# A change to a kernel

A Trainium2 kernel in raw Bass. Each change is traced through the code before it is run; then its result is given, and at the end why.

## The inputs

From the reference program:

~~~python
D_MODEL = 1024
BATCH = 1
SEQ = 1024
DEPTH = 1
POOL_WINDOWS = (2, 4, 8, 16)
POOL_GROUPS = len(POOL_WINDOWS)
POOL_WIDTH = D_MODEL // 2
POOL_GROUP_DIM = POOL_WIDTH // POOL_GROUPS
HEAD_DIM = 64
ATTN_WIDTH = D_MODEL // 2
N_HEADS = ATTN_WIDTH // HEAD_DIM
Q_BLOCK = 128
N_BRANCHES = 2
D_FF = ((8 * D_MODEL + 3 * 256 - 1) // (3 * 256)) * 256
RMS_EPS = 1e-6
IN_SPLITS = (POOL_WIDTH, ATTN_WIDTH, ATTN_WIDTH, ATTN_WIDTH, N_HEADS, D_MODEL, D_MODEL)
IN_WIDTH = sum(IN_SPLITS)
kernel_name = "hybrid_pool_fox_gated_block"
_drawn_inputs = setup_inputs
def setup_inputs(seed: int = 0) -> dict:
    key = jax.random.key(seed)
    ks = jax.random.split(key, 16)
    f32 = jnp.float32
    n = lambda k, shape, fan_in: jax.random.normal(k, shape, f32) * (fan_in ** -0.5)
    return {
        "x": jax.random.normal(ks[0], (BATCH, SEQ, D_MODEL), f32),
        "norm1_g": 1.0 + 0.02 * jax.random.normal(ks[1], (DEPTH, D_MODEL), f32),
        "w_in": n(ks[2], (DEPTH, D_MODEL, IN_WIDTH), D_MODEL),
        "b_forget": 2.0 + 0.5 * jax.random.normal(ks[3], (DEPTH, N_HEADS), f32),
        "pool_mix": n(ks[4], (DEPTH, POOL_GROUPS, POOL_GROUP_DIM, POOL_GROUP_DIM), POOL_GROUP_DIM),
        "pool_scale": 1.0 + 0.1 * jax.random.normal(ks[5], (DEPTH, POOL_WIDTH), f32),
        "w_pool_out": n(ks[6], (DEPTH, POOL_WIDTH, D_MODEL), POOL_WIDTH),
        "w_attn_out": n(ks[7], (DEPTH, ATTN_WIDTH, D_MODEL), ATTN_WIDTH),
        "w_out": n(ks[8], (DEPTH, D_MODEL, D_MODEL), D_MODEL),
        "norm2_g": 1.0 + 0.02 * jax.random.normal(ks[9], (DEPTH, D_MODEL), f32),
        "w_ffn_gate": n(ks[10], (DEPTH, D_MODEL, D_FF), D_MODEL),
        "w_ffn_up": n(ks[11], (DEPTH, D_MODEL, D_FF), D_MODEL),
        "w_ffn_down": n(ks[12], (DEPTH, D_FF, D_MODEL), D_FF),
        "norm_f_g": 1.0 + 0.02 * jax.random.normal(ks[13], (D_MODEL,), f32),
    }
def setup_inputs(seed=0):
    import zlib
    import numpy as np
    out = dict(_drawn_inputs(seed))
    spreads = {}
    factors = {'norm1_g': 4.346, 'norm2_g': 4.239, 'norm_f_g': 2.742}
    for name, (base, spread) in spreads.items():
        noise = np.random.default_rng([zlib.crc32(name.encode()), seed]).standard_normal(out[name].shape)
        drawn = base * np.exp(spread * noise) if base else spread * noise
        out[name] = __import__('jax').numpy.asarray(drawn.astype(out[name].dtype))
    for name, factor in factors.items():
        out[name] = (out[name] * factor).astype(out[name].dtype)
    return out
~~~

## The kernel

This version passes the check below. Parts that the changes do not touch are left out, as marked.

~~~python
import concourse.bass as bass
from concourse import mybir
from contextlib import ExitStack
P = 128
S = 1024
D = 1024
NT = S // P
KD = D // P
HALF = 512
BW = 512
NH = 8
DH = 64
NG = 4
DFF = 2816
KF = DFF // P
# ... lines 16 to 22 left out
VH = VF // 2
C_U3 = 14
C_GATE = C_U3 + 1
C_OUT = C_GATE + 3 * KD
C_FFN = C_OUT + 2 * KD
C_DOWN = C_FFN + 2 * KF
C_END = C_DOWN + 2 * KF
# ... lines 30 to 41 left out
def wait(eng, sem, value):
    if not isinstance(value, int) or value > 0:
        eng.wait_ge(sem, value)
def qk_units(p, n):
    return n + 1 if isinstance(p, int) and p == 0 else 6 * p - 1 + n
def fill_units(p, n, last):
    return 4 + 6 * 3 + n - 4 if last else 6 * p + 4 + n
def hybrid_block(nc, x, norm1_g, w_in, b_forget, pool_mix, pool_scale, w_pool_out, w_attn_out,
# ... lines 50 to 69 left out
    ctx = ExitStack()
    with ctx:
        base = -(-nc.sbuf_base // 32) * 32
        slab_words = (nc.sbuf_usable_end - base) // 4 // 8 * 8 - 16
        ctx.enter_context(nc.sbuf_tensor("slab", [P, slab_words], f32))
        end = base + slab_words * 4
        at = [base]
        def place(name, shape, dt=f32):
            n = 4
            for d in shape[1:]:
                n *= d
            t = nc.alloc_sbuf_tensor_at(name, shape, dt, offset=at[0])
            at[0] += -(-n // 32) * 32
            assert at[0] <= end, (name, at[0] - end)
            return t
        w_raw = [place(f"w_raw{i}", [P, 1024]) for i in range(2)]
        w_hi = [place(f"w_hi{i}", [P, 1024], f32r) for i in range(2)]
        w_lo = [place(f"w_lo{i}", [P, 1024], f32r) for i in range(2)]
        after_ring = at[0]
        w_end_hi = place("w_end_hi", [P, 1024], f32r)
        w_end_lo = place("w_end_lo", [P, 1024], f32r)
        at[0] = after_ring
        h_hi = place("h_hi", [P, KD, S], f32r)
        h_lo = place("h_lo", [P, KD, S], f32r)
        gain_at = at[0]
        u_st = place("u_st", [P, S])
        at[0] = gain_at
        gain = place("gain", [P, D])
        ident = place("ident", [P, P])
        ident_r = place("ident_r", [P, P], f32r)
        mask_f = place("mask_f", [P, P])
        mask_r = place("mask_r", [P, P], f32r)
        tri = place("tri", [P, P])
        ones = place("ones", [P, P])
        neg_half = place("neg_half", [P, 1])
        ssq = place("ssq", [P, 24])
        var = place("var", [P, 24])
        rstd = place("rstd", [P, 24])
        negmax = [place(f"negmax{i}", [P, 1]) for i in range(2)]
        rowsum = [place(f"rowsum{i}", [P, 1]) for i in range(2)]
# ... lines 110 to 112 left out
        phase = at[0]
        v_raw = place("v_raw", [P, NT, BW])
        after_v = at[0]
# ... lines 116 to 130 left out
        at[0] = after_v
# ... lines 132 to 145 left out
        at[0] = phase
# ... lines 147 to 150 left out
        after_branches = at[0]
# ... lines 152 to 157 left out
        pool_lo = [place(f"pool_lo{i}", [P, S], f32r) for i in range(2)]
        mix_raw = place("mix_raw", [P, NG, P])
        mix_hi = place("mix_hi", [P, NG, P], f32r)
        mix_lo = place("mix_lo", [P, NG, P], f32r)
        sig_p = place("sig_p", [P, S])
        sig_a = place("sig_a", [P, S])
        at_sig = at[0] - 2 * 4 * S
        at[0] = after_branches
        merged = place("merged", [P, KD, S])
        after_merged = at[0]
        at[0] = phase
        x2 = place("x2", [P, NT, D])
        xn2 = place("xn2", [P, NT, D])
        assert at[0] <= after_branches
        at[0] = after_merged
        le_hi = [place(f"le_hi{i}", [P, HALF], f32r) for i in range(2)]
        le_lo = [place(f"le_lo{i}", [P, HALF], f32r) for i in range(2)]
        junk_e = place("junk_e", [P, D])
        assert at[0] <= at_sig
        at[0] = phase
        prod = place("prod", [P, KF, S])
        after_prod = at[0]
        sig_g = [place(f"sig_g{i}", [P, HALF]) for i in range(2)]
        silu = [place(f"silu{i}", [P, HALF]) for i in range(2)]
        at[0] = after_prod
        lg_hi = [place(f"lg_hi{i}", [P, HALF], f32r) for i in range(2)]
        lg_lo = [place(f"lg_lo{i}", [P, HALF], f32r) for i in range(2)]
        y = place("y", [P, 4, D])
        y_out = [place(f"y_out{i}", [P, D]) for i in range(2)]
        junk_g = place("junk_g", [P, D])
        ps = ctx.enter_context(nc.psum_tensor("ps", [P, 8, HALF], f32))
        ps_flat = ps[:].rearrange("p b n -> p (b n)")
        def sem(name):
            return ctx.enter_context(nc.semaphore(name))
        s_wraw = [sem(f"s_wraw{i}") for i in range(2)]
        s_whi, s_wlo = sem("s_whi"), sem("s_wlo")
        s_gain = sem("s_gain")
        s_const = sem("s_const")
        s_cid = sem("s_cid")
        s_x = [sem(f"s_x{i}") for i in range(2)]
        s_wv = [sem(f"s_wv{i}") for i in range(4)]
        s_wvhi, s_wvlo = sem("s_wvhi"), sem("s_wvlo")
        s_fb = sem("s_fb")
        s_sq, s_var, s_rstd = sem("s_sq"), sem("s_var"), sem("s_rstd")
        s_xn = sem("s_xn")
        s_tp = sem("s_tp")
        s_hshi, s_hthi = sem("s_hshi"), sem("s_hthi")
        s_hslo, s_htlo = sem("s_hslo"), sem("s_htlo")
# ... lines 206 to 230 left out
        s_sgp, s_sga, s_mul, s_mrg = sem("s_sgp"), sem("s_sga"), sem("s_mul"), sem("s_mrg")
        s_lhi, s_llo = sem("s_lhi"), sem("s_llo")
        s_kused, s_tile = sem("s_kused"), sem("s_tile")
        s_add = sem("s_add")
        s_xr = [sem(f"s_xr{i}") for i in range(2)]
        s_x2st = sem("s_x2st")
        s_xn2, s_tp2, s_h2hi, s_h2lo = sem("s_xn2"), sem("s_tp2"), sem("s_h2hi"), sem("s_h2lo")
# ... lines 238 to 243 left out
        def _(sp):
# ... lines 245 to 356 left out
            for n in range(2 * KD):
                rows_chunk(C_OUT + n, 0, wout_d, n % KD)
# ... lines 359 to 365 left out
                if 3 <= n < 3 + NT:
                    sp.dma_start(x2[:, n - 3, :], x_d[n - 3]).then_inc(s_xr[(n - 3) // 4], 16)
            load_cols(C_FFN, 0, wgate_d, 0)
            load_cols(C_FFN + 1, 0, wup_d, 0)
            for t in range(NT):
                wait(sp, s_add, 2 * (t + 1))
                sp.dma_start(x2_d[t], x2[:, t, :]).then_inc(s_x2st, 16)
            with sp.Fori(1, KF) as m:
                load_cols(C_FFN, 2 * m, wgate_d, m * P)
                load_cols(C_FFN + 1, 2 * m, wup_d, m * P)
            wait(sp, s_xn2, NT)
            sp.dma_start(gain[:], norm_f_g.partition_broadcast(P)).then_inc(s_gain, 16)
            def down_chunks(j0, j1, hh):
                with sp.Fori(j0, j1) as j:
                    for u in range(2):
                        rows_chunk(C_DOWN + KF * hh + u, 2 * j, wdown_d, 2 * j + u)
            down_chunks(0, KF // 2 - 3, 0)
            wait(sp, s_x2st, 16 * NT)
            wait(sp, s_prod, 2 * KF)
            for tt in range(4):
                sp.dma_start(y[:, tt, :], x2_d[tt]).then_inc(s_yld, 16)
            down_chunks(KF // 2 - 3, KF // 2, 0)
            down_chunks(0, KF // 2, 1)
            wait(sp, s_out[0], 16 * 4)
            wait(sp, s_out[1], 16 * 4)
        @block.gpsimd
        def _(pool):
            g = nc.gpsimd
            def w_low(c, dc=0, width=1024):
                end = c in (C_FFN - 1, C_END - 1)
                hi, lo = (w_end_hi, w_end_lo) if end else (w_hi[c % 2], w_lo[c % 2])
                wait(pool, s_whi, c + 1 + dc)
                g.tensor_tensor(lo[:, 0:width], w_raw[c % 2][:, 0:width], hi[:, 0:width].bitcast(f32),
                                ALU.subtract).then_inc(s_wlo, 1)
            def inv_root(n, col):
                wait(pool, s_var, n + 1)
                g.tensor_tensor(rstd[:, bass.ds(col, 1)], var[:, bass.ds(col, 1)], neg_half[:],
                                ALU.pow).then_inc(s_rstd, 1)
            g.memset(neg_half[:], -0.5).then_inc(s_cid, 1)
            g.memset(ident[:], 0.0).then_inc(s_cid, 1)
            pool.wait_ge(s_cid, 2)
            g.affine_select(out=ident[:], in_=ident[:], compare_op=ALU.not_equal, fill=1.0, base=0,
                            pattern=[[-1, P]], channel_multiplier=1).then_inc(s_const, 1)
            inv_root(0, 0)
            inv_root(1, 1)
            g.memset(mask_f[:], 0.0).then_inc(s_cid, 1)
            g.memset(tri[:], 1.0).then_inc(s_cid, 1)
            g.memset(ones[:], 1.0).then_inc(s_const, 1)
            g.memset(f_one[:], 1.0).then_inc(s_const, 1)
# ... lines 415 to 424 left out
            w_low(0)
            w_low(1)
            def stack_low(p, e):
# ... lines 428 to 430 left out
                if not isinstance(p, int) or 2 * p + e > 1:
# ... lines 432 to 447 left out
            w_low(2)
            stack_low(0, 0)
            w_low(3)
            wait(pool, s_wlo, 4)
            def attention(p, last):
                stack_low(p, 1)
                v_low(p, 1)
                if not last:
                    w_low(4, 4 * p, 512)
                    w_low(5, 4 * p, 512)
                    stack_low(p + 1, 0)
                    v_low(p + 1, 0)
                    w_low(6, 4 * p)
                    w_low(7, 4 * p)
                    wait(pool, s_wlo, 4 * p + 8)
                else:
                    for c in range(C_GATE + 1, C_GATE + 4):
                        w_low(c)
# ... lines 466 to 472 left out
                wait(pool, s_ahi, n + 1)
                g.tensor_tensor(a_lo[:, n, :], a_raw[n % 2][:], a_hi[:, n, :].bitcast(f32),
                                ALU.subtract).then_inc(s_alo, 1)
            for n in range(NG):
                a_low(n)
                if n == 1:
                    w_low(C_GATE + 4)
            for c in range(C_GATE + 5, C_GATE + 8):
                w_low(c)
            with pool.Fori(1, KD // 2) as j:
                for i in range(6):
                    w_low(C_GATE + 2 + i, 6 * j)
            for c in range(C_OUT + 2, C_FFN):
                w_low(c)
# ... lines 487 to 495 stand in the diff
            w_low(C_DOWN + 2)
            w_low(C_DOWN + 3)
            with pool.Fori(0, KF // 2 - 1) as j:
                w_low(C_DOWN + 4, 2 * j)
                w_low(C_DOWN + 5, 2 * j)
            for n in range(4):
                w_low(C_DOWN + KF + 2 + n)
                inv_root(16 + n, 16 + n)
            with pool.Fori(0, (KF - 6) // 2 - 1) as j:
                w_low(C_DOWN + KF + 6, 2 * j)
                w_low(C_DOWN + KF + 7, 2 * j)
            w_low(C_END - 2)
            w_low(C_END - 1)
            for n in range(4, 8):
                inv_root(16 + n, 16 + n)
        @block.scalar
        def _(act):
            a = nc.scalar
            def w_high(c, dc=0, width=1024):
                wait(act, s_wraw[c % 2], 32 * (c // 2 + 1) + 16 * dc)
                hi = w_end_hi if c in (C_FFN - 1, C_END - 1) else w_hi[c % 2]
                a.activation(hi[:, 0:width], w_raw[c % 2][:, 0:width], ACT.Copy).then_inc(s_whi, 1)
            def square(j, u):
                wait(act, s_x[u], 16 * (j + 1))
                wait(act, s_tp, 2 * (2 * j + u - 1))
                a.activation(xn[u][:], xt[u][:], ACT.Square,
                             accum_out=ssq[:, bass.ds(2 * j + u, 1)]).then_inc(s_sq, 1)
            def high_h(j, u):
                t = 2 * j + u
                wait(act, s_v, t - 1)
                for b in range(2):
                    wait(act, s_tp, 2 * t + b + 1)
                    src = ps[:, 2 * u + b, :].rearrange("p (k n) -> p k n", n=P)
                    a.activation(hs_hi[u][:, 4 * b:4 * b + 4, :], src, ACT.Copy).then_inc(s_hshi, 1)
                    a.activation(h_hi[:, 4 * b:4 * b + 4, bass.ds(t * P, P)], src, ACT.Copy).then_inc(s_hthi, 1)
            def evac_v(j, u):
                t = 2 * j + u
                wait(act, s_v, t + 1)
                a.activation(v_raw[:, bass.ds(t, 1), 0:VH],
                             ps[:, 4 + 2 * u, 0:VH].rearrange("p (o n) -> p o n", o=1),
# ... lines 536 to 553 left out
            w_high(0)
            w_high(1)
# ... lines 556 to 562 left out
            def evac_qk(p, n, bank):
                wait(act, s_pj, qk_units(p, n))
                dst = (q_raw, k_raw)[n // 2]
                a.activation(dst[:, HALF * (n % 2):HALF * (n % 2) + HALF], ps[:, bank, :], ACT.Copy,
                             scale=(DH ** -0.5 if n < 2 else 1.0)).then_inc(s_pjev, 1)
            def evac_u(p, n, last):
# ... lines 569 to 572 left out
                a.activation(dst[:, HALF * (n % 2):HALF * (n % 2) + HALF], ps[:, 7, :],
# ... lines 574 to 599 left out
            def evac_t(p, s):
# ... lines 601 to 603 left out
                for r in range(ROUNDS[s]):
                    n = min(4, i + 1 - 4 * r)
                    wait(act, s_th, RPAIR * p + RSUM[s] + r + 1)
                    a.activation(pt_hi[:, 4 * r:4 * r + n, (i % 4) * P:(i % 4) * P + P],
                                 ps[:, 4, 0:n * P].rearrange("p (k n) -> p k n", n=P),
                                 ACT.Copy).then_inc(s_evh, 1)
            def evac_pv(p, g4):
                wait(act, s_pv, 4 * p + g4 + 1)
                wait(act, s_pvev, 4 * p + g4)
                a.activation(pv_tmp[:], ps[DH:2 * DH, 6, :], ACT.Copy).then_inc(s_pvt, 1)
            def f_high(b):
                act.wait_ge(s_frow, b + 1)
                a.activation(f_hi[:, 0, HALF * b:HALF * b + HALF].bitcast(f32r),
                             ps[0:NH, 1 + b, :], ACT.Copy).then_inc(s_fhi, 1)
# ... lines 618 to 624 left out
            w_high(2)
# ... lines 626 to 631 left out
            w_high(3)
# ... lines 633 to 636 left out
            def attention(p, last):
                for s in range(16):
# ... lines 639 to 644 left out
                    unit, _, until = (FILL_LAST if last else FILL).get(s, (0, 0, 0))
# ... lines 646 to 653 left out
                    if unit == 3:
                        w_high(5, 4 * p, 512)
# ... lines 656 to 660 left out
                    if last:
                        if unit in (5, 7, 9):
                            w_high(C_GATE + (unit - 3) // 2)
                        continue
                    if unit == 1:
                        w_high(4, 4 * p, 512)
                    if unit == 5:
                        w_high(6, 4 * p)
                        w_high(7, 4 * p)
# ... lines 670 to 679 left out
            for src, dst, done in ((q_raw, sig_p, s_sgp), (k_raw, sig_a, s_sga)):
                for b in range(2):
                    h = slice(HALF * b, HALF * b + HALF)
                    a.activation(dst[:, h], src[:, h], ACT.Sigmoid).then_inc(done, 1)
# ... lines 684 to 692 left out
            def pp_high(n):
                g = NG - 1 - n
                for b in range(2):
                    wait(act, s_mix, 2 * n + b + 1)
                    a.activation(pp_hi[:, g, HALF * b:HALF * b + HALF], ps[:, 6 - 2 * (n % 2) + b, :], ACT.Copy,
                                 scale=pscale[:, g:g + 1]).then_inc(s_pph, 1)
            def sigmoids(m, i):
                s_in, s_done, dst, bank = ((s_gp, s_sgp, sig_p, 0), (s_ga, s_sga, sig_a, 2))[i]
                for b in range(2):
                    wait(act, s_in, 2 * m + b - 1)
                    if b == 0:
                        wait(act, s_mrg, m)
                    a.activation(dst[:, HALF * b:HALF * b + HALF], ps[:, bank + b, :],
                                 ACT.Sigmoid).then_inc(s_done, 1)
            def gates(j, u):
                m, c = 2 * j + u, C_GATE + 3 * u
                for i in range(2):
                    sigmoids(m, i)
                    w_high(c + 2 + i, 6 * j)
                wait(act, s_ay, 2 * m + 2)
                w_high(c + 4, 6 * j)
# ... lines 714 to 717 left out
            w_high(C_GATE + 4)
# ... lines 719 to 724 left out
            w_high(C_GATE + 5)
# ... lines 726 to 729 left out
            w_high(C_GATE + 6)
# ... lines 731 to 733 left out
            w_high(C_GATE + 7)
# ... lines 735 to 737 left out
            def left_high(n, src, k, hh, dst):
                a.activation(dst[n % 2][:], src[:, k, HALF * hh:HALF * hh + HALF] if isinstance(k, int)
                             else src[:, bass.ds(k, 1), HALF * hh:HALF * hh + HALF].rearrange("p o n -> p (o n)"),
                             ACT.Copy).then_inc(s_lhi, 1)
            def norm_square(n, src, junk):
                wait(act, s_sq, n)
                a.activation(junk[:], src, ACT.Square, accum_out=ssq[:, n:n + 1]).then_inc(s_sq, 1)
            act.wait_ge(s_mrg, 2)
            left_high(0, merged, 0, 0, le_hi)
            left_high(1, merged, 1, 0, le_hi)
            for n in range(2 * KD - 2):
                if n == KD - 1:
                    wait(act, s_tile, 4)
                else:
                    wait(act, s_kused, n + 1 - n // KD)
                wait(act, s_mrg, min(n + 3, KD))
                left_high(n + 2, merged, (n + 2) % KD, (n + 2) // KD, le_hi)
                if n < 2 * KD - 3:
                    w_high(C_OUT + 2 + n)
                if n == 2 * KD - 4:
                    w_high(C_FFN - 1)
                if n in (8, 9, 10, 11):
                    wait(act, s_add, 2 * (n - 7))
                    norm_square(n, x2[:, n - 8, :], junk_e)
            def h2_high(t):
# ... lines 763 to 779 stand in the diff
                a.activation(sig_g[b][:], ps[:, 4 - 4 * (m % 2) + b, :], ACT.Sigmoid).then_inc(s_sig, 1)
            def ffn(m, dm, first=False):
                for b in range(2):
                    ffn_gate(m, dm, b, 0)
                    if first and b == 0:
                        for t in range(6, 8):
                            h2_high(t)
                w_high(C_FFN + 2 + 2 * m, 2 * dm)
                wait(act, s_fu, 2 * m + 2 * dm + 2)
                w_high(C_FFN + 3 + 2 * m, 2 * dm)
            ffn(0, 0, True)
            ffn(1, 0)
            with act.Fori(1, KF // 2) as j:
                ffn(0, 2 * j)
                ffn(1, 2 * j)
# ... lines 795 to 798 left out
            def down(n, dn, hh, k):
                wait(act, s_kused, used0 + n + 1 - hh + dn)
                left_high(n, prod, k, hh, lg_hi)
                w_high(C_DOWN + 2 + n, dn)
# ... lines 803 to 807 left out
            w_high(C_DOWN + KF)
            wait(act, s_tile, 8 + 4)
            left_high(1, prod, 1, 1, lg_hi)
            w_high(C_DOWN + KF + 1)
# ... lines 812 to 814 left out
            for i in range(6):
                down(KF + i, 0, 1, 2 + i)
                if i < 4:
                    wait(act, s_add, 16 + 2 * (i + 1))
                    norm_square(16 + i, y[:, i, :], junk_g)
# ... lines 820 to 826 left out
            w_high(C_END - 1)
            wait(act, s_kused, used0 + 2 * KF - 3)
            left_high(1, prod, KF - 1, 1, lg_hi)
            for t in range(4):
                wait(act, s_add, 16 + 2 * (5 + t))
                norm_square(20 + t, y[:, t, :], junk_g)
# ... lines 833 to 836 left out
        def _(dve):
            v = nc.vector
            def variance(n):
                wait(dve, s_sq, n + 1)
                v.tensor_scalar(var[:, bass.ds(n, 1)], ssq[:, bass.ds(n, 1)], 1.0 / D, EPS,
                                ALU.mult, ALU.add).then_inc(s_var, 1)
            def normalise(n, dst, src, done):
                wait(dve, s_rstd, n + 1)
                v.scalar_tensor_tensor(dst, src, rstd[:, bass.ds(n, 1)], gain[:],
                                       ALU.mult, ALU.mult).then_inc(done, 1)
            def norm_x(j, u):
                variance(2 * j + u)
                wait(dve, s_tp, 2 * (2 * j + u - 1))
                normalise(2 * j + u, xn[u][:], xt[u][:], s_xn)
            def low_h(j, u):
                t = 2 * j + u
                wait(dve, s_v, t - 1)
                for b in range(2):
                    wait(dve, s_hshi, 2 * t + b + 1)
                    wait(dve, s_hthi, 2 * t + b + 1)
                    v.tensor_tensor(hs_lo[u][:, 4 * b:4 * b + 4, :],
                                    ps[:, 2 * u + b, :].rearrange("p (k n) -> p k n", n=P),
# ... lines 859 to 861 left out
                v.tensor_copy(h_lo[:, :, bass.ds(t * P, P)], hs_lo[u][:].bitcast(f32)).then_inc(s_htlo, 1)
            def evac_v(j, u):
                t = 2 * j + u
                wait(dve, s_v, t + 1)
                v.tensor_copy(v_raw[:, bass.ds(t, 1), VH:BW],
                              ps[:, 5 + 2 * u, 0:BW - VH].rearrange("p (o n) -> p o n", o=1))
                v.tensor_copy(fz[:, bass.ds(t, 1), :],
                              ps[:, 5 + 2 * u, BW - VH:VH].rearrange("p (o n) -> p o n", o=1)).then_inc(s_vev_d, 1)
# ... lines 870 to 905 left out
            v.tensor_copy(fa[:], ps[:, 0, 0:NT * NH].rearrange("p (t h) -> p t h", h=NH)).then_inc(s_fz, 1)
            for b in range(2):
                dve.wait_ge(s_fhi, 2 * b + 2)
                dst = f_hi[:, 1, HALF * b:HALF * b + HALF]
                v.tensor_tensor(dst.bitcast(f32r), ps[0:NH, 1 + b, :], f_hi[:, 0, HALF * b:HALF * b + HALF],
# ... lines 911 to 946 left out
            def evac_t(p, s):
# ... lines 948 to 950 left out
                for r in range(ROUNDS[s]):
                    n = min(4, i + 1 - 4 * r)
                    wait(dve, s_tl, RPAIR * p + RSUM[s] + r + 1)
                    v.tensor_copy(pt_lo[:, 4 * r:4 * r + n, (i % 4) * P:(i % 4) * P + P],
                                  ps[:, 5, 0:n * P].rearrange("p (k n) -> p k n", n=P)).then_inc(s_evl, 1)
            def evac_pv(p, g4):
                wait(dve, s_pvt, 4 * p + g4 + 1)
                wait(dve, s_atst[g4 % 2], 16 * (2 * p + g4 // 2))
                v.tensor_tensor(at_st[g4 % 2][:], ps[0:DH, 6, :], pv_tmp[:], ALU.add).then_inc(s_pvev, 1)
# ... lines 960 to 993 left out
            def chain(ins):
                link[0] += 1
                ins.then_inc(s_dve, 1)
                dve.wait_ge(s_dve, link[0])
            def pp_low(n):
                g = NG - 1 - n
                for b in range(2):
                    wait(dve, s_pph, 2 * n + b + 1)
                    v.scalar_tensor_tensor(pp_lo[:, g, HALF * b:HALF * b + HALF],
                                           ps[:, 6 - 2 * (n % 2) + b, :], pscale[:, g:g + 1],
# ... lines 1004 to 1039 left out
            def merge(j):
                for u in range(2):
                    m = 2 * j + u
                    for s_in, s_gate, sig, bank in ((s_py, s_sgp, sig_p, 4), (s_ay, s_sga, sig_a, 6)):
                        for b in range(2):
# ... lines 1045 to 1047 left out
                            v.tensor_tensor(sig[:, h], ps[:, bank + b, :], sig[:, h], ALU.mult).then_inc(s_mul, 1)
                    wait(dve, s_mul, 4 * m + 4)
                    v.tensor_tensor(merged[:, bass.ds(m, 1), :],
                                    sig_p[:].rearrange("p (o n) -> p o n", o=1),
                                    sig_a[:].rearrange("p (o n) -> p o n", o=1), ALU.add).then_inc(s_mrg, 1)
            merge(0)
            with dve.Fori(1, KD // 2) as j:
                merge(j)
            def left_low(n, src, k, hh, hi, lo):
                s_ap = (src[:, k, HALF * hh:HALF * hh + HALF] if isinstance(k, int)
                        else src[:, bass.ds(k, 1), HALF * hh:HALF * hh + HALF].rearrange("p o n -> p (o n)"))
                v.tensor_tensor(lo[n % 2][:], s_ap, hi[n % 2][:].bitcast(f32), ALU.subtract).then_inc(s_llo, 1)
            def add_tile(t, n, dst):
                wait(dve, s_tile, n + 1)
                for f in range(2):
                    d = dst[:, HALF * f:HALF * f + HALF]
                    v.tensor_tensor(d, ps[:, 2 * (t % 4) + f, :], d, ALU.add).then_inc(s_add, 1)
            def h2_low(t):
                for b in range(2):
# ... lines 1067 to 1073 stand in the diff
            for n in range(2 * KD):
                dve.wait_ge(s_lhi, n + 1)
                left_low(n, merged, n % KD, n // KD, le_hi, le_lo)
                if n == KD:
                    dve.wait_ge(s_xr[0], 64)
                    dve.wait_ge(s_gain, 32)
                    for t in range(4):
                        add_tile(t, t, x2[:, t, :])
                if KD + 1 < n < KD + 6:
                    norm2(n - 2 - KD)
# ... lines 1084 to 1098 stand in the diff
                v.tensor_tensor(silu[b][:], ps[:, 4 - 4 * (m % 2) + b, :], sig_g[b][:], ALU.mult).then_inc(s_silu, 1)
            def prod_half(m, dm, b):
                wait(dve, s_fu, 2 * m + 2 * dm + b + 1)
                wait(dve, s_silu, 2 * m + 2 * dm + b + 1)
                v.tensor_tensor(prod[:, bass.ds(m + dm, 1), HALF * b:HALF * b + HALF],
                                ps[:, 6 - 4 * (m % 2) + b, :].rearrange("p (o n) -> p o n", o=1),
                                silu[b][:].rearrange("p (o n) -> p o n", o=1), ALU.mult).then_inc(s_prod, 1)
            def ffn(m, dm, first=False):
                if first:
                    silu_half(m, dm, 0)
                    for t in range(6, 8):
                        h2_low(t)
                    prod_half(m, dm, 0)
                    silu_half(m, dm, 1)
                    prod_half(m, dm, 1)
# ... lines 1114 to 1124 left out
            l0 = 2 * KD
            def down(n, dn, hh, k):
                wait(dve, s_lhi, l0 + n + dn + 1)
# ... lines 1128 to 1134 left out
            for t in range(4):
                add_tile(t, 8 + t, y[:, t, :])
            down(KF + 1, 0, 1, 1)
            def final(n, t):
                variance(16 + n)
# ... lines 1140 to 1148 left out
            add_tile(4, 12, y[:, 0, :])
            for t in range(4):
                if t < 3:
                    add_tile(5 + t, 13 + t, y[:, 1 + t, :])
                final(4 + t, t)
        @block.tensor
        def _(pe):
            mm = nc.tensor.matmul
            def group(bank, stats, movs, first=True, last=True):
                n = len(stats)
                for i in range(n):
                    ins = mm(bank, stats[i], movs[i], start=first and i == 0, stop=last and i == n - 1)
                return ins
            def three(wh, wl, hh, hl):
                return wh + wh + wl, hh + hl + hh
            def w_tiles(c, k0, n):
                cut = lambda t: [t[c % 2][:, P * k:P * k + P] for k in range(k0, k0 + n)]
                return cut(w_hi), cut(w_lo)
            def cols(hi, lo, b, n, k0=0):
                cut = lambda t: [t[:, k, HALF * b:HALF * b + HALF] for k in range(k0, k0 + n)]
                return cut(hi), cut(lo)
            def column_product(c, b, bank):
                return group(ps[:, bank, :], *three(*w_tiles(c, 0, KD), *cols(h_hi, h_lo, b, KD)))
            def transpose_x(j, u):
# ... lines 1173 to 1176 left out
                for b in range(2):
                    for k in range(4):
                        ins = nc.tensor.transpose(ps[:, 2 * u + b, P * k:P * k + P],
                                                  xn[u][:, (4 * b + k) * P:(4 * b + k + 1) * P], ident[:])
                    ins.then_inc(s_tp, 1)
            def v_product(j, u):
# ... lines 1183 to 1187 left out
                for k in range(KD):
                    if isinstance(t, int) and t == 0 and k % 2 == 0:
                        pe.wait_ge(s_wvlo, k // 2 + 1)
                    for i, (l, r) in enumerate(((hs_hi, wv_hi), (hs_hi, wv_lo), (hs_lo, wv_hi))):
                        for b in range(2):
                            ins = mm(ps[:, 4 + 2 * u + b, 0:VH], l[u][:, k, :], r[:, k, VH * b:VH * b + VH],
                                     start=(k == 0 and i == 0), stop=(k == KD - 1 and i == 2))
                ins.then_inc(s_v, 1)
# ... lines 1196 to 1212 left out
            for n in range(4):
                if n % 2 == 0:
                    wait(pe, s_wlo, 1 + n // 2)
                column_product(n // 2, n % 2, 7 - n).then_inc(s_pj, 1)
                if n == 0:
                    pe.wait_ge(s_fz, 4)
                    mm(ps[:, 0, 0:NT * NH], tri[:], fe[:].rearrange("p t h -> p (t h)"), start=True, stop=False)
                    for t in range(NT - 1):
                        rest = NT - 1 - t
                        ins = mm(ps[:, 0, NH * (t + 1):NH * NT].rearrange("p (t h) -> p t h", h=NH), ones[:],
                                 fe[:, t:t + 1, :].to_broadcast([P, rest, NH]),
                                 start=False, stop=(t == NT - 2))
                    ins.then_inc(s_fcum, 1)
                if n == 1:
                    pe.wait_ge(s_fz, 5)
                    for b in range(2):
                        for t in range(4):
                            ins = nc.tensor.transpose(ps[0:NH, 1 + b, P * t:P * t + P], fa[:, 4 * b + t, :], ident[:])
                        ins.then_inc(s_frow, 1)
            def scores(p, s):
# ... lines 1233 to 1242 left out
                for h in range(0, n, HALF):
                    w = min(HALF, n - h)
                    bank = ps[:, 2 * (s % 2) + h // HALF, :]
                    diag = h + w == n
                    mm(bank[:, 0:w], q1[e][:, qt], k1[e][:, h:h + w], start=True, stop=False)
                    ins = mm(bank[:, 0:w], q2[e][:, qt], k2[e][:, h:h + w], start=False, stop=not diag)
                    if diag:
                        ins = mm(bank[:, w - P:w], ident_r[:], mask_r[:], start=False, stop=True)
                ins.then_inc(s_s, 1)
            def transposes(p, s, r):
                i = s % 8
                n = min(4, i + 1 - 4 * r)
                for src, ready, free, done, bank in ((p_hi, s_phi, s_evh, s_th, 4), (p_lo, s_plo, s_evl, s_tl, 5)):
                    if r == 0:
                        wait(pe, ready, 16 * p + s + 1)
                    wait(pe, free, RPAIR * p + RSUM[s] + r)
                    for k in range(n):
                        ins = nc.tensor.transpose(ps[:, bank, P * k:P * k + P].bitcast(f32r),
                                                  src[s % 2][:, (4 * r + k) * P:(4 * r + k + 1) * P], ident_r[:])
                    ins.then_inc(done, 1)
            def values(p, s):
# ... lines 1264 to 1269 left out
                for x_, pt in enumerate((pt_hi, pt_lo)):
                    for k in range(nk):
                        q0 = max(0, k - 4 * g) * P
                        ins = mm(ps[:, 6, q0:HALF], vs[e][:, k, :], pt[:, k, q0:HALF],
                                 start=(x_ == 0 and k == 0), stop=(x_ == 1 and k == nk - 1))
                ins.then_inc(s_pv, 1)
            def fill(p, s, last):
# ... lines 1277 to 1283 left out
                if n < 4 or last:
                    st, mv = three(*w_tiles(n // 2 % 2, 0, KD), *cols(h_hi, h_lo, n % 2, KD))
                else:
                    st, mv = [], []
                    for k0 in range(0, KD, 4):
                        part = three(*w_tiles(k0 // 4, 0, 4), *cols(h_hi, h_lo, n % 2, 4, k0))
                        st, mv = st + part[0], mv + part[1]
                ins = group(ps[:, 7, :], st[a:b], mv[a:b], first=(a == 0), last=(b == 3 * KD))
                if b == 3 * KD:
                    ins.then_inc(s_pj, 1)
# ... lines 1294 to 1313 left out
            def mix(n):
                g = NG - 1 - n
                wait(pe, s_pvev, 16)
                wait(pe, s_pjev, fill_units(3, 10, True))
                wait(pe, s_mixlo, 1)
                wait(pe, s_plh, n + 1)
                wait(pe, s_pll, n + 1)
                wait(pe, s_pph, 2 * (n - 1))
                wait(pe, s_ppl, 2 * (n - 1))
                for b in range(2):
                    h = slice(HALF * b, HALF * b + HALF)
                    w, l = mix_hi[:, g, :], mix_lo[:, g, :]
                    hi, lo = pool_hi[n % 2][:, h], pool_lo[n % 2][:, h]
                    group(ps[:, 6 - 2 * (n % 2) + b, :], [w, w, l], [hi, lo, hi]).then_inc(s_mix, 1)
            pe.wait_ge(s_exp, 64)
            pe.wait_ge(s_evh, 4 * RPAIR)
            pe.wait_ge(s_evl, 4 * RPAIR)
# ... lines 1331 to 1337 stand in the diff
                hi, lo, done, bank = ((pp_hi, pp_lo, s_py, 4), (a_hi, a_lo, s_ay, 6))[i]
                for b in range(2):
                    group(ps[:, bank + b, :],
                          *three(*w_tiles(c, 4 * i, 4), *cols(hi, lo, b, 4))).then_inc(done, 1)
            gate(1, C_GATE + 2, 0, 0)
            mix(0)
            gate(1, C_GATE + 3, 0, 1)
            for n in range(1, NG):
                mix(n)
            wait(pe, s_wlo, C_GATE + 5)
            pe.wait_ge(s_alo, NG)
            pe.wait_ge(s_ppl, 2 * NG - 2)
            pe.wait_ge(s_pph, 2 * NG - 2)
            branch(C_GATE + 4, 1)
            pe.wait_ge(s_ppl, 2 * NG)
# ... lines 1353 to 1359 stand in the diff
                for u in range(2):
                    m, c = 2 * j + u, C_GATE + 3 * u
# ... lines 1362 to 1368 stand in the diff
                cut = slice(P * t, P * t + P)
                hi, lo = lhi[n % 2][:, cut], llo[n % 2][:, cut]
                whi, wlo = (w_end_hi, w_end_lo) if c in (C_FFN - 1, C_END - 1) else (w_hi[c % 2], w_lo[c % 2])
                for i, (l, w) in enumerate(((hi, whi), (hi, wlo), (lo, whi))):
                    for f in range(2):
                        ins = mm(ps[:, 2 * t + f, :], l, w[:, HALF * f:HALF * f + HALF],
                                 start=first and i == 0, stop=last and i == 2)
                return ins
            def row_step(n, c, lhi, llo, first, last, free=None):
                for t in range(4):
                    if free is not None:
                        free(t)
                    ins = row_tile(t, n, c, lhi, llo, first, last)
                    if last:
# ... lines 1383 to 1389 stand in the diff
                    row_tile(t, n, c, lhi, llo, False, False)
                    if t == 0:
# ... lines 1392 to 1397 stand in the diff
                else:
                    pe.wait_ge(s_mul, 4 * KD - 6 + 2 * t)
            for n in range(2 * KD - 2):
                pe.wait_ge(s_wlo, C_OUT + n + 1)
# ... lines 1402 to 1423 stand in the diff
                    wait(pe, s_silu if i == 0 else s_prod, 2 * m + 2 * dm - 2)
                    for b in range(2):
                        column_product(C_FFN + i, b, 4 - 4 * (m % 2) + 2 * i + b).then_inc(done, 1)
            for b in range(2):
                pe.wait_ge(s_h2lo, NT * (b + 1))
# ... lines 1429 to 1438 stand in the diff
                ffn(1, 2 * j)
            pe.wait_ge(s_prod, 2 * KF)
            l0 = 2 * KD
            def down(n, dn, first=False, last=False, free=None):
                wait(pe, s_wlo, C_DOWN + n + 1 + dn)
                wait(pe, s_llo, l0 + n + 1 + dn)
                row_step(n, C_DOWN + n, lg_hi, lg_lo, first, last, free)
            for hh in range(2):
                n0 = KF * hh
                down(n0, 0, first=True, free=(lambda t: pe.wait_ge(s_add, 18 + 2 * t)) if hh else None)
                down(n0 + 1, 0)
                with pe.Fori(1, KF // 2 - 1) as j:
                    down(n0, 2 * j)
                    down(n0 + 1, 2 * j)
                if hh == 0:
                    down(n0 + KF - 2, 0)
                    down(n0 + KF - 1, 0, last=True)
            row_end(2 * KF - 2, C_END - 2, lg_hi, lg_lo, l0)
# ... lines 1457 to 1472 left out
~~~

## The check

Each version is built for the chip and then run in the instruction-level simulator with its race detector on. The run must end, and the outputs must be finite and agree with the reference within bounds. A version can fail by a data race, a semaphore race, a deadlock, NaN or inf, wrong values, a read of memory that it has not written, or a refusal by the build. The simulator fills memory that was never written with NaN and refuses most reads of bytes that still belong to an earlier tile. The race detector takes semaphore waits and drains, with what follows from them, as order. Queue order serves between TensorE's matmuls and transposes, except in the row-tile case below; on another engine it does not order a compute instruction's write after an earlier compute instruction's read, whatever the distance. It also counts as data races, when nothing orders them, two engines on one PSUM bank and 32-partition quadrant, reads included; two matmuls from different row tiles of one tiling mode into one bank and quadrant; and two Pool instructions in which different Q7 cores both read or both write the same 16 partitions, the cores being counted from each operand's start partition. A wait on an engine's compute instruction covers its earlier compute instructions. Most reads of SBUF or PSUM bytes last written under another tensor's name are refused, padding included.

## Change 1, to the kernel above

~~~diff
--- before.py
+++ after.py
@@ -487,9 +487,10 @@
                 if c - C_OUT - 2 >= 8 and c - C_OUT - 2 < 12:
                     inv_root(c - C_OUT - 2, c - C_OUT - 2)
             for n in range(4):
+                if n == 2:
+                    w_low(C_FFN)
                 inv_root(12 + n, 12 + n)
-                if n >= 2:
-                    w_low(C_FFN + n - 2)
+            w_low(C_FFN + 1)
             with pool.Fori(0, KF) as m:
                 w_low(C_FFN + 2, 2 * m)
                 w_low(C_FFN + 3, 2 * m)
@@ -763,17 +764,24 @@
                 for b in range(2):
                     wait(act, s_tp2, 2 * t + b + 1)
                     a.activation(h_hi[:, 4 * b:4 * b + 4, t * P:t * P + P],
-                                 ps[:, 2 * (t if t < 4 else t % 2) + b, :].rearrange("p (k n) -> p k n", n=P),
+                                 ps[:, 2 * (t % 2) + b, :].rearrange("p (k n) -> p k n", n=P),
                                  ACT.Copy).then_inc(s_h2hi, 1)
-            for t in range(4):
-                if t == 3:
-                    wait(act, s_tile, 8)
-                    w_high(C_FFN)
-                wait(act, s_add, 2 * (5 + t))
-                norm_square(12 + t, x2[:, 4 + t, :], junk_e)
+            def square2(t):
+                wait(act, s_add, 2 * (t + 1))
+                norm_square(8 + t, x2[:, t, :], junk_e)
+            square2(4)
+            h2_high(0)
+            square2(5)
+            h2_high(1)
+            square2(6)
+            wait(act, s_tile, 8)
+            w_high(C_FFN)
+            h2_high(2)
+            h2_high(3)
+            square2(7)
             w_high(C_FFN + 1)
-            for t in range(6):
-                h2_high(t)
+            h2_high(4)
+            h2_high(5)
             def ffn_gate(m, dm, b, n):
                 wait(act, s_fg, 2 * m + 2 * dm + b + 1)
                 wait(act, s_silu, 2 * m + 2 * dm + b - 1)
@@ -1067,7 +1075,7 @@
                     wait(dve, s_h2hi, 2 * t + b + 1)
                     hd = h_hi[:, 4 * b:4 * b + 4, t * P:t * P + P]
                     v.tensor_tensor(h_lo[:, 4 * b:4 * b + 4, t * P:t * P + P],
-                                    ps[:, 2 * (t if t < 4 else t % 2) + b, :].rearrange("p (k n) -> p k n", n=P),
+                                    ps[:, 2 * (t % 2) + b, :].rearrange("p (k n) -> p k n", n=P),
                                     hd.bitcast(f32), ALU.subtract).then_inc(s_h2lo, 1)
             def norm2(t):
                 normalise(KD + t, xn2[:, t, :], x2[:, t, :], s_xn2)
@@ -1084,15 +1092,17 @@
                 if KD < n < KD + 5:
                     variance(n - 1)
             dve.wait_ge(s_xr[1], 64)
-            for t in range(4):
-                add_tile(4 + t, 4 + t, x2[:, 4 + t, :])
-                if t:
-                    variance(KD + 3 + t)
-                    norm2(3 + t)
+            for t in range(4, 8):
+                add_tile(t, t, x2[:, t, :])
+                if t > 4:
+                    variance(KD + t - 1)
+                    h2_low(t - 5)
+            h2_low(3)
             variance(KD + 7)
-            norm2(7)
-            for t in range(6):
-                h2_low(t)
+            for t in range(4, 8):
+                norm2(t)
+            h2_low(4)
+            h2_low(5)
             def silu_half(m, dm, b):
                 wait(dve, s_sig, 2 * m + 2 * dm + b + 1)
                 wait(dve, s_prod, 2 * m + 2 * dm + b - 1)
@@ -1331,7 +1341,8 @@
             def gate(m, c, dc, i):
                 done, free, bank = ((s_gp, s_sgp, 0), (s_ga, s_sga, 2))[i]
                 wait(pe, s_wlo, c + 1 + dc)
-                wait(pe, free, 2 * m)
+                if not isinstance(m, int):
+                    wait(pe, free, 2 * m)
                 for b in range(2):
                     column_product(c, b, bank + b).then_inc(done, 1)
             def branch(c, i):
@@ -1353,7 +1364,7 @@
             pe.wait_ge(s_pph, 2 * NG)
             branch(C_GATE + 4, 0)
             wait(pe, s_wlo, C_GATE + 6)
-            wait(pe, s_mrg, 1)
+            wait(pe, s_mul, 4)
             branch(C_GATE + 5, 0)
             branch(C_GATE + 5, 1)
             with pe.Fori(1, KD // 2) as j:
@@ -1362,7 +1373,7 @@
                     gate(m, c, 6 * j, 0)
                     gate(m, c + 1, 6 * j, 1)
                     wait(pe, s_wlo, c + 3 + 6 * j)
-                    wait(pe, s_mrg, m)
+                    wait(pe, s_mul, 4 * m)
                     branch(c + 2, 0)
                     branch(c + 2, 1)
             def row_tile(t, n, c, lhi, llo, first, last):
@@ -1383,7 +1394,7 @@
                         ins.then_inc(s_tile, 1)
                 if not last:
                     ins.then_inc(s_kused, 1)
-            def row_end(n, c, lhi, llo, l0=0):
+            def row_end(n, c, lhi, llo, l0=0, between=lambda t: None):
                 pe.wait_ge(s_wlo, c + 1)
                 pe.wait_ge(s_llo, l0 + n + 1)
                 for t in range(4):
@@ -1392,6 +1403,7 @@
                         pe.wait_ge(s_wlo, c + 2)
                         pe.wait_ge(s_llo, l0 + n + 2)
                     row_tile(t, n + 1, c + 1, lhi, llo, False, True).then_inc(s_tile, 1)
+                    between(t)
             def free_e(t):
                 if t < 2:
                     pe.wait_ge(s_sga, 2 * KD)
@@ -1402,22 +1414,21 @@
                 pe.wait_ge(s_llo, n + 1)
                 row_step(n, C_OUT + n, le_hi, le_lo, n % KD == 0, n % KD == KD - 1,
                          free_e if n == 0 else (lambda t: pe.wait_ge(s_add, 2 * t + 2)) if n == KD else None)
-            row_end(2 * KD - 2, C_OUT + 2 * KD - 2, le_hi, le_lo)
             def transpose_h2(t):
-                pair = t if t < 4 else t % 2
                 wait(pe, s_xn2, t + 1)
-                wait(pe, s_add, 2 * (5 + t) if t < 4 else 16)
-                if t >= 4:
-                    before = t - 4 if t < 6 else t - 2
-                    wait(pe, s_h2lo, 2 * (before + 1))
-                    wait(pe, s_h2hi, 2 * (before + 1))
+                if t < 2:
+                    wait(pe, s_add, 2 * (5 + t))
+                else:
+                    wait(pe, s_h2lo, 2 * (t - 1))
+                    wait(pe, s_h2hi, 2 * (t - 1))
                 for b in range(2):
                     for k in range(4):
-                        ins = nc.tensor.transpose(ps[:, 2 * pair + b, P * k:P * k + P],
+                        ins = nc.tensor.transpose(ps[:, 2 * (t % 2) + b, P * k:P * k + P],
                                                   xn2[:, t, (4 * b + k) * P:(4 * b + k + 1) * P], ident[:])
                     ins.then_inc(s_tp2, 1)
-            for t in range(6):
-                transpose_h2(t)
+            row_end(2 * KD - 2, C_OUT + 2 * KD - 2, le_hi, le_lo,
+                    between=lambda t: transpose_h2(t - 1) if t else None)
+            transpose_h2(3)
             def ffn(m, dm):
                 for i, done in enumerate((s_fg, s_fu)):
                     wait(pe, s_wlo, C_FFN + 2 * m + i + 1 + 2 * dm)
@@ -1429,10 +1440,17 @@
                 pe.wait_ge(s_h2hi, NT * (b + 1))
                 for i, done in enumerate((s_fg, s_fu)):
                     wait(pe, s_wlo, C_FFN + i + 1)
-                    column_product(C_FFN + i, b, 4 + 2 * i + b).then_inc(done, 1)
+                    wait(pe, s_add, 14 + 2 * i)
+                    st, mv = three(*w_tiles(C_FFN + i, 0, KD), *cols(h_hi, h_lo, b, KD))
+                    cut, bank = 3 * KD // 2, ps[:, 4 + 2 * i + b, :]
+                    group(bank, st[:cut], mv[:cut], last=False)
+                    if b == 0 and i == 1:
+                        transpose_h2(6)
+                        transpose_h2(7)
+                    group(bank, st[cut:], mv[cut:], first=False).then_inc(done, 1)
                     if b == 0 and i == 0:
-                        for t in range(6, 8):
-                            transpose_h2(t)
+                        transpose_h2(4)
+                        transpose_h2(5)
             ffn(1, 0)
             with pe.Fori(1, KF // 2) as j:
                 ffn(0, 2 * j)
~~~

### Trace

1. Hunks in order.
- Pool: `w_low(C_FFN)` goes ahead of `inv_root(14)`, and `w_low(C_FFN + 1)` follows `inv_root(15)`. It touches w_hi/w_lo slots, s_wlo and s_rstd.
- ACT: `h2_high` takes banks `2 * (t % 2) + b`. Squares 12..15 interleave with `h2_high(0..5)`, and `wait(act, s_tile, 8)` now stands after `h2_high(0)` and `h2_high(1)`.
- DVE `h2_low`: same bank change. `h2_low(0)` and `h2_low(1)` go between the adds, `h2_low(2)` and `h2_low(3)` after the last one, and norm2(4..7) comes after them.
- PE `gate`: the `free` wait is dropped for integer m.
- PE branches: `s_mrg` waits become `s_mul` 4 and 4m.
- PE `row_end`: a `between(t)` callback is added. `transpose_h2` uses banks 0..3 with new waits and runs inside the last output rows.
- PE first ffn: each column product is split in two, with waits s_add 14 and 16, and transposes 4..7 are placed in it.

2. Constants. C_GATE = 15, C_OUT = 39, C_FFN = 55. The last two output chunks are 53 (slot 1) and 54. Chunk 54 = C_FFN - 1 uses `w_end_hi, w_end_lo`.

3. Pool order. `inv_root(12)` and `inv_root(13)` need s_var 13 and 14. `w_low(55)` needs s_whi 56, given by `w_high(C_FFN)` after s_tile 8. `inv_root(14)` then needs s_var 15, from DVE's variance(14) after square2(6), which precedes `w_high(C_FFN)` on ACT. No cycle: that square needs s_add 14 and s_sq 14, the latter from ACT's own square2(5), and stands behind h2_high(0) and h2_high(1), whose counts step 4 follows; DVE's `norm2(6)` is the later consumer.

4. Could the interleave deadlock? PE finishes tiles 0 and 1 (s_tile 6), then transpose_h2(0) waits s_xn2 1 and s_add 10, met by add_tile(4) on s_tile 5. Tile 2 gives s_tile 7, and transpose_h2(1) waits s_add 12, met by add_tile(5). Tile 3 gives s_tile 8 before transpose_h2(2), which waits s_h2lo 2 and s_h2hi 2.
 ACT: square2(4) on s_add 10, h2_high(0) on s_tp2 1 and 2, square2(5) on s_add 12, h2_high(1) on s_tp2 3 and 4, square2(6) on s_add 14, then s_tile 8. DVE: add 4; add 5, variance 12, h2_low(0); add 6, variance 13, h2_low(1); add 7, variance 14, h2_low(2); h2_low(3). Each count comes from an instruction already issued in those lists. s_tile 8 does not need anything later on ACT. No hang.

5. PSUM of the transposes. Tiles 0 and 1 own banks 0,1 and 2,3. add_tile(4) reads 0,1 and gives s_add 9 and 10; transpose_h2(0) waits for 10. add_tile(5) reads 2,3; transpose_h2(1) waits for 12. transpose_h2(2) reuses 0,1 after s_h2lo 2 and s_h2hi 2, which cover both readers of transpose 0. transpose_h2(3) waits 4, transpose 7 waits 12. ACT reads before DVE within a half, since h2_low waits `s_h2hi` 2t+b+1. The banks are ordered.

6. SBUF of `h2_high(0)`. Its destination is `h_hi[:, 4 * b:4 * b + 4, t * P:t * P + P]`. The layout reads `after_ring = at[0]`, then `w_end_hi = place(...)`, `w_end_lo = place(...)`, `at[0] = after_ring`, `h_hi = place("h_hi", [P, KD, S], f32r)`. One k of h_hi is 1024 × 4 = 4096 bytes, the size of each w_end tile. So h_hi[:,0,:] is exactly w_end_hi and h_hi[:,1,:] is exactly w_end_lo. With b = 0 and t = 0 the write covers k 0..3, columns 0..127: w_end_hi[:, 0:128] and w_end_lo[:, 0:128]. h2_high(1) covers columns 128..255.

7. Who still reads w_end then? `row_end` calls `row_tile(t, n + 1, c + 1, ...)` with c + 1 = 54 for each t; it reads `w[:, HALF * f:HALF * f + HALF]` of both w_end tiles, columns 0..511 at f = 0 included. Tiles 0 and 1 precede transpose_h2(0) on PE, so s_tp2 covers them. Tiles 2 and 3 come after it.

8. Does a wait hold h2_high(0) back until tiles 2 and 3 are done? ACT's waits before it are s_add 10 and s_sq 12 in square2(4), then s_tp2 1 and 2. s_add 10 follows s_tile 5. s_tp2 2 follows tile 1. None follows tile 2 or 3. In the old order `wait(act, s_tile, 8)` stood before every h2_high; now it stands only ahead of h2_high(2).

9. Does a wait hold the reading tiles behind, or order the two otherwise? Tile 2 comes straight after transpose_h2(0), with no wait on ACT's write. Tile 3 follows transpose_h2(1), whose waits are s_xn2 2 and s_add 12; add_tile(5) precedes h2_low(0) on DVE, so neither implies h2_high(0). ACT's write to h_hi and PE's read of w_end are therefore unordered. h2_high(1) likewise meets tile 3: s_tp2 3 follows tile 2 only. If the write lands first, the weights are overwritten and the bytes carry h_hi's name at the read, a schedule-dependent second form of the same fault.

10. Remaining places, weights. `w_high(C_FFN)` rewrites w_hi[1], last read as chunk 53 by row_end; s_tile 8 precedes it. `w_high(C_FFN + 1)` rewrites slot 0, whose last matmul use was chunk 52. Both hold.

11. Branch waits: s_mul 4m covers the four multiplies of unit m - 1, which are the readers of banks 4..7. The add into merged reads only sig_p and sig_a, so s_mrg is not needed for PSUM. For the integer gate(1, ...) call shown, m is 0 or 1; the definition's third argument shows `gate(1, C_GATE + 2, 0, 0)` as m = 1. Its old wait of 2 on `s_sgp`/`s_sga` concerns banks 0..3 read by sigmoids or by earlier activity. The ACT lines at 684 to 692 and the neighbouring PE lines are partly left out. In the printed lines, sigmoids over q_raw/k_raw give the first two increments of each semaphore, so a wait of 2 covered those SBUF readings only, and unit 0's pre-activations may come through q_raw and k_raw. Nothing printed contradicts dropping it.

12. First ffn. Banks 4,5 wait s_add 14 (add_tile(6)); banks 6,7 wait 16 (add_tile(7)). The half groups keep start on the first matmul only, and transposes 6 and 7 in the middle write banks 0..3, so the flags of bank 6 are untouched. Transposes 4 and 5 need s_xn2 and s_h2lo 6 and 8, already reached. Transposes 6 and 7 need h2_low(4) and h2_low(5), which ACT and DVE issue before waiting on s_fg or s_sig. This closes.

13. Weighing. The overlap of h_hi with w_end is fixed by the placement lines, and no chain orders h2_high(0) against tiles 2 and 3 or h2_high(1) against tile 3. The missing order exists on every schedule, so a data race in SBUF is forecast; a refused stale-name read or wrong values would be consequences of particular timing and rank below it.

Verdict before the run: it fails with a data race (chance of passing: 4 in 100).

### Result

The version read memory that it had not written, or went out of bounds.

~~~text
RuntimeError: Attempt to read data for sbuf tensor w_end_hi_55 (id: 13) accessed memory that's potentially conflicting with
  - h_hi_57 (line 81, 
~~~

## Trying a fix

Steps 6 to 9 found this: `w_end_hi_55` (id 13) is the tile that chunk 54 reads, `h_hi_57` what `h2_high` writes there; the message is cut after "line 81,". ACT must hold `s_tile` 8 before `h2_high(0)`, the first write over both w_end tiles.

~~~diff
--- before.py
+++ after.py
@@ -771,9 +771,9 @@
                 norm_square(8 + t, x2[:, t, :], junk_e)
             square2(4)
+            wait(act, s_tile, 8)
             h2_high(0)
             square2(5)
             h2_high(1)
             square2(6)
-            wait(act, s_tile, 8)
             w_high(C_FFN)
             h2_high(2)
~~~

`s_tile` 8 is posted by tile 3, the last reader of both w_end tiles, so every `h2_high` now follows those reads. The new risk is a deadlock, but tile 3 needs only `transpose_h2(1)`, whose `s_add` 12 comes from `add_tile(5)`, ahead of `variance(12)` and `h2_low(0)` on DVE. `w_high(C_FFN)` stays behind the wait. A hidden fault in left-out lines, such as the dropped gate wait, remains possible but small. Chance of passing: 88 in 100.

The patched version passed the check.

The pass confirms that the moved wait closes the fault under the check; it was not run on a chip. This cures it but gives up the overlap of `h2_high(0)` and `h2_high(1)` with tiles 2 and 3, and holds `square2(5)` and `square2(6)` too. Deferring PE's transposes was another place, so not "must". "Needs only `transpose_h2(1)`" omits `transpose_h2(0)`. "The last reader" holds for chunk 54; `C_END - 1` follows. The gate hunk is not proven alone.

## Why change 1 failed

Once the write has landed first, the check's own rule decides the form of the failure: most reads of bytes last written under another tensor's name are refused, this matmul's among them. Before the change, `wait(act, s_tile, 8)` stood before every `h2_high` and kept chunk 54's weights until tile 3 had read them. A chip could give wrong values: nothing ordered the write, and the matmul could take activations as weights.

The trace in hindsight. Steps 6 to 9 reach the cause. Step 13 goes wrong: "a refused stale-name read or wrong values would be consequences of particular timing and rank below it." It assumed that the race report is met first because the missing order holds on every schedule, although step 9 had already described exactly the read that the check refuses. It should have followed the likely schedule: `row_tile(t, n, c, ...)` puts 3 × 2 = 6 matmuls of chunk 53 between `transpose_h2(0)` and tile 2's first chunk-54 read, while `h2_high(0)` needs one activation over 512 elements per half, with no wait on those matmuls; tile 3's reads come later still. That pointed to the refused read.

Step 11 closes with "Nothing printed contradicts dropping it", which proves nothing. The patched version keeps that hunk and passed; no second fault was named. Step 11 also takes m from the "third argument", but in `def gate(m, c, dc, i)` it is the first; and its "SBUF readings only" overlooks that a wait on an engine's compute instruction covers its earlier compute instructions.

Step 12's "already reached" holds for s_h2lo 6 and 8, through PE's wait for `NT * (b + 1)`, but not for s_xn2, since `norm2(4)` and `norm2(5)` follow `h2_low(3)` on DVE; PE waits for them there, and no fault follows.

To carry over. When a write moves ahead of a completion wait, find every tensor placed over its bytes and its remaining reads. If the write can land before such a read, weigh the stale-name refusal as a first failure beside the race.
